# A change to a kernel

A Trainium2 kernel in Tile. Each change is traced through the code before it is run; then its result is given, and at the end why.

## The inputs

From the reference program:

~~~python
D_MODEL = 2048
BATCH = 1
SEQ = 256
DEPTH = 2
CHUNK = 64
LEFT_CHUNKS = 8
BAND = (LEFT_CHUNKS + 1) * CHUNK
HEAD_DIM = 128
N_HEADS_TOTAL = D_MODEL // HEAD_DIM
N_HEADS_MEM = 4
N_HEADS_MAIN = N_HEADS_TOTAL - N_HEADS_MEM
W_MAIN = N_HEADS_MAIN * HEAD_DIM
W_MEM = N_HEADS_MEM * HEAD_DIM
N_MEM = 256
D_FF = 4 * D_MODEL
REL_CLIP = 256
Q_BLOCK = 128
N_A = DEPTH // 2
N_B = DEPTH - N_A
EPS = 1e-6
kernel_name = "yoco_chunked_relpos_stickbreaking_memory_block"
_drawn_inputs = setup_inputs
def setup_inputs(seed: int = 0) -> dict:
    key = jax.random.key(seed)
    ks = jax.random.split(key, 16)
    f32 = jnp.float32
    nrm = lambda k, shape, s: jax.random.normal(k, shape, f32) * s
    gain = lambda k, shape: 1.0 + 0.05 * jax.random.normal(k, shape, f32)
    return {
        "x": nrm(ks[0], (BATCH, SEQ, D_MODEL), 1.0),
        "mem": nrm(ks[1], (BATCH, N_MEM, D_MODEL), 1.0),
        "norm_attn": gain(ks[2], (DEPTH, D_MODEL)),
        "norm_mem": gain(ks[3], (DEPTH, D_MODEL)),
        "norm_mlp": gain(ks[4], (DEPTH, D_MODEL)),
        "w_in_a": nrm(ks[5], (N_A, D_MODEL, 3 * W_MAIN + W_MEM), D_MODEL ** -0.5),
        "qk_gain_a": gain(ks[6], (N_A, 2, HEAD_DIM)),
        "rel_bias": nrm(ks[7], (N_A, 2 * REL_CLIP + 1, N_HEADS_MAIN), 0.1),
        "norm_kv": gain(ks[8], (D_MODEL,)),
        "w_kv_shared": nrm(ks[9], (D_MODEL, 2 * W_MAIN), D_MODEL ** -0.5),
        "w_q_b": nrm(ks[10], (N_B, D_MODEL, W_MAIN + W_MEM), D_MODEL ** -0.5),
        "w_mem_kv": nrm(ks[11], (DEPTH, D_MODEL, 2 * W_MEM), D_MODEL ** -0.5),
        "qk_gain_mem": gain(ks[12], (DEPTH, 2, HEAD_DIM)),
        "w_o": nrm(ks[13], (DEPTH, D_MODEL, D_MODEL), D_MODEL ** -0.5),
        "w_mlp_in": nrm(ks[14], (DEPTH, D_MODEL, D_FF), D_MODEL ** -0.5),
        "w_mlp_out": nrm(ks[15], (DEPTH, D_FF, D_MODEL), D_FF ** -0.5),
    }
def setup_inputs(seed=0):
    import zlib
    import numpy as np
    out = dict(_drawn_inputs(seed))
    spreads = {}
    factors = {'norm_attn': 3.75,
     'norm_mem': 8.0,
     'qk_gain_a': 5.636,
     'rel_bias': 4.152,
     'norm_kv': 2.882,
     'qk_gain_mem': 8.0}
    for name, (base, spread) in spreads.items():
        noise = np.random.default_rng([zlib.crc32(name.encode()), seed]).standard_normal(out[name].shape)
        drawn = base * np.exp(spread * noise) if base else spread * noise
        out[name] = __import__('jax').numpy.asarray(drawn.astype(out[name].dtype))
    for name, factor in factors.items():
        out[name] = (out[name] * factor).astype(out[name].dtype)
    return out
~~~

## The kernel

This version passes the check below. Parts that the changes do not touch are left out, as marked.

~~~python
from collections import deque
from contextlib import ExitStack
import concourse.bass as bass
import concourse.tile as tile
from concourse import mybir
from concourse.masks import make_identity
from concourse._compat import with_exitstack
F32 = mybir.dt.float32
F32R = mybir.dt.float32r
AF = mybir.ActivationFunctionType
ALU = mybir.AluOpType
AX = mybir.AxisListType
PSUM = bass.MemoryType.PSUM
P = 128
D = 2048
T = 256
KT = D // P
NH = 12
NM = 4
HD = 128
FF = 8192
NCH = FF // D
EPS = 1e-6
QSCALE = HD ** -0.5
MASKED = -3.0e38
REL = 513
G_ATTN0, G_ATTN1, G_MEM0, G_MEM1, G_MLP0, G_MLP1, G_KV = (16 * i for i in range(7))
G_QK = 7 * 16
N_SMALL = G_QK + 6
WO_ORDER = [12, 13, 14, 15] + list(range(12))
AHEAD = 3
FIRST = 4
FIRST_UP = 2
WARM_UP = 10
THREE, FOUR = (0, 2, 4), (0, 2, 4, 6)
SEVEN = [
# ... lines 37 to 39 left out
def group_order(sevens):
    others = [(j, col) for col in "12" for j in range(KT // 2) if j not in sevens]
    behind = (1, 2, 3) if len(sevens) == 3 else (1, 2)
    steps = []
    for j in sevens:
        for i in range(4):
            steps.append((j, i))
            if i in behind:
                steps.append(others.pop(0))
    return steps + others
class InOrder:
    def __init__(self, tc, engine):
        self._tc, self._engine = tc, engine
    def __getattr__(self, name):
        fn = getattr(self._engine, name)
        def call(*args, **kwargs):
            return self._tc.keep_in_program_order(fn(*args, **kwargs))
        return call
class Gathered:
    def __init__(self, ap):
        self.ap = ap
class Sevenfold:
    def __init__(self, left, right):
        self.sides = (left, right)
        self.raw = None
        self.step = 0
class Engines:
    def __init__(self, tc):
        nc = tc.nc
        self.tensor = InOrder(tc, nc.tensor)
        self.vector, self.scalar, self.gpsimd, self.sync = nc.vector, nc.scalar, nc.gpsimd, nc.sync
# ... lines 71 to 88 left out
):
    nc = Engines(tc)
    const = ctx.enter_context(tc.tile_pool(name="const", bufs=1))
    raws = ctx.enter_context(tc.tile_pool(name="raws", bufs=6))
    his = ctx.enter_context(tc.tile_pool(name="his", bufs=4))
    los = ctx.enter_context(tc.tile_pool(name="los", bufs=5))
    acts = ctx.enter_context(tc.tile_pool(name="acts", bufs=2))
    grp = ctx.enter_context(tc.tile_pool(name="grp", bufs=13))
    wide = ctx.enter_context(tc.tile_pool(name="wide", bufs=7))
    nar = ctx.enter_context(tc.tile_pool(name="nar", bufs=6))
    tiny = ctx.enter_context(tc.tile_pool(name="tiny", bufs=4))
    ps_mm = ctx.enter_context(tc.tile_pool(name="ps_mm", bufs=4, space=PSUM))
    ps_s = ctx.enter_context(tc.tile_pool(name="ps_s", bufs=2, space=PSUM))
    ps_t = ctx.enter_context(tc.tile_pool(name="ps_t", bufs=1, space=PSUM))
    ps_y = ctx.enter_context(tc.tile_pool(name="ps_y", bufs=1, space=PSUM))
    nc.scalar.preload_act_table_set("natural_log_exp_and_others")
    zeros = wide.tile([P, P], F32, name="zeros", tag="wide")
    nc.vector.memset(zeros[:], 0.0)
    cold = ps_s.tile([P, 512], F32, name="cold", tag="s")
    for _ in range(WARM_UP):
        nc.tensor.matmul(cold[:, :P], zeros[:], zeros[:], start=True, stop=True)
    sm = const.tile([P, N_SMALL], F32, name="sm")
    ident = const.tile([P, P], F32, name="ident")
    make_identity(tc.nc, ident[:])
    neg_ones = const.tile([P, P], F32, name="neg_ones")
    nc.gpsimd.memset(neg_ones[:], -1.0)
    neg_tri = wide.tile([P, P], F32, name="neg_tri", tag="wide")
# ... lines 116 to 119 left out
    neg_tri_r = const.tile([P, P], F32R, name="neg_tri_r")
    nc.scalar.copy(neg_tri_r[:], neg_tri[:])
    neg_half = const.tile([P, 4], F32, name="neg_half")
# ... lines 123 to 126 left out
    def parts(raw, hi, lo, shared=False):
        n = 256 if shared else raw.shape[-1]
        nc.scalar.copy(hi[:, :n], raw[:, :n])
        if shared:
            nc.vector.tensor_copy(hi[:, n:], raw[:, n:])
        nc.vector.tensor_tensor(lo, raw, hi.bitcast(F32), op=ALU.subtract)
    def prepare_pair(load, split):
        i = state["next"]
        state["next"] = i + 2
        units = [
            (
                stream[n],
                raws.tile([P, 1024], F32, name=f"raw{n}", tag="raw"),
                his.tile([P, 1024], F32R, name=f"hi{n}", tag="hi"),
                los.tile([P, 1024], F32R, name=f"lo{n}", tag="lo"),
# ... lines 142 to 155 left out
    def prepare_seven(i, seven):
        if seven.step == 0:
            seven.raw = []
            for n, ap in enumerate(seven.sides):
                raw = raws.tile([P, 1024], F32, name=f"raw{i}_{n}", tag="raw")
                nc.sync.dma_start(raw[:].rearrange("p (o x) -> p o x", o=4), ap)
                seven.raw.append(raw[:].rearrange("p (o k n) -> p k o n", o=4, k=2))
        left, right = seven.raw
        b11, b21, b12, b22 = left[:, 0], left[:, 1], right[:, 0], right[:, 1]
        hi = his.tile([P, 1024], F32R, name=f"hi{i}", tag="hi")
        lo = los.tile([P, 1024], F32R, name=f"lo{i}", tag="lo")
        hi4 = hi[:].rearrange("p (k o n) -> p k o n", o=4, k=2)
        lo4 = lo[:].rearrange("p (k o n) -> p k o n", o=4, k=2)
        src = left if seven.step in (0, 3) else right
        if seven.step == 1:
            src, hi4, lo4 = b22, hi4[:, 0], lo4[:, 0]
# ... lines 172 to 179 left out
        seven.step += 1
        prepared.append((hi, lo))
    def prepare():
        i = state["next"]
        if i >= len(stream):
            return
        state["next"] = i + 1
        if isinstance(stream[i], Sevenfold):
            prepare_seven(i, stream[i])
            return
        raw = raws.tile([P, 1024], F32, name=f"raw{i}", tag="raw")
        hi = his.tile([P, 1024], F32R, name=f"hi{i}", tag="hi")
        lo = los.tile([P, 1024], F32R, name=f"lo{i}", tag="lo")
        if isinstance(stream[i], Gathered):
            nc.sync.dma_start(raw[:].rearrange("p (o x) -> p o x", o=4), stream[i].ap)
            turned = raw[:].rearrange("p (o k n) -> p k o n", o=4, k=2)
            hi4 = hi[:].rearrange("p (k o n) -> p k o n", o=4, k=2)
            lo4 = lo[:].rearrange("p (k o n) -> p k o n", o=4, k=2)
            nc.scalar.copy(hi4, turned)
            nc.vector.tensor_tensor(lo4, turned, hi4.bitcast(F32), op=ALU.subtract)
            prepared.append((hi, lo))
            return
        nc.sync.dma_start(raw[:], stream[i])
        parts(raw[:], hi[:], lo[:])
        prepared.append((hi, lo))
    def weights(held=0):
        while len(prepared) < AHEAD + 1 - held and state["next"] < len(stream):
            prepare()
        return prepared.popleft()
    waiting = deque()
    active = []
    clock = {"slot": 0, "last": -99}
    def start_side(g):
        active.append(g)
    def queue_side(g, gap):
        waiting.append((g, gap, clock["slot"] + 5))
    def slot():
        clock["slot"] += 1
        if waiting and clock["slot"] >= max(clock["last"] + waiting[0][1], waiting[0][2]):
            active.append(waiting.popleft()[0])
            clock["last"] = clock["slot"]
        for g in list(active):
            try:
                next(g)
            except StopIteration:
                active.remove(g)
    def finish_side():
        while waiting or active:
            slot()
    def mm(o, lhs, rhs, start, stop):
        nc.tensor.matmul(o, lhs, rhs, start=start, stop=stop)
    width = {"last": "narrow"}
    def tile_by_tokens(banks, act, unit, k2, kt, early=False):
        hi, lo = unit
        h512 = hi[:, k2 * 512 : (k2 + 1) * 512]
        l512 = lo[:, k2 * 512 : (k2 + 1) * 512]
        steps = []
        for m in range(2):
            a_hi = act[:, kt, m * P : (m + 1) * P]
            a_lo = act[:, kt, T + m * P : T + (m + 1) * P]
            steps.append((0, banks[m][:], a_hi, h512, kt == 0, False))
            steps.append((2, banks[m][:], a_hi, l512, False, False))
            steps.append((1, banks[m][:], a_lo, h512, False, kt == KT - 1))
        if early:
            steps.sort(key=lambda step: step[0])
        for step in steps:
            mm(*step[1:])
    def unit_by_tokens(banks, act, half):
        unit = weights()
        for k2 in range(2):
            tile_by_tokens(banks, act, unit, k2, 2 * half + k2)
    def tokens_major(act, evacuate):
        banks = [ps_mm.tile([P, 512], F32, name="acc", tag="acc") for _ in range(2)]
        width["last"] = "wide"
        for half in range(8):
            unit_by_tokens(banks, act, half)
            if half == 7:
                evacuate(banks)
            slot()
    def first_two(act, evacuate_a, evacuate_b):
        a = [ps_s.tile([P, 512], F32, name="accs", tag="s") for _ in range(2)]
        b = [ps_mm.tile([P, 512], F32, name="acc", tag="acc") for _ in range(2)]
        for half in range(2):
            units = [weights(), weights(held=1)]
            for k2 in range(2):
                for banks, unit in zip((a, b), units):
                    tile_by_tokens(banks, act, unit, k2, 2 * half + k2, True)
                slot()
        for half in range(2, 8):
            unit_by_tokens(a, act, half)
            if half == 7:
                evacuate_a(a)
            slot()
            unit_by_tokens(b, act, half)
            if half == 7:
                evacuate_b(b)
            slot()
    def wide_ones(bank, hi, act, order, start, stop):
        for k8 in range(8):
            w = slice(k8 * P, (k8 + 1) * P)
            nc.tensor.matmul(
                bank[:], hi[:, w], act[:, order[k8], :], start=start and k8 == 0,
                stop=stop and k8 == 7, skip_group_check=True,
            )
        width["last"] = "wide"
    def narrow_ones(bank, lo, act, order, start, stop):
        for k8 in range(8):
            w = slice(k8 * P, (k8 + 1) * P)
            nc.tensor.matmul(
                bank[:, T:], lo[:, w], act[:, order[k8], :T], start=start and k8 == 0,
                stop=stop and k8 == 7, skip_group_check=True,
            )
        width["last"] = "narrow"
    def half_unit(bank, act, order, first, last):
        hi, lo = weights()
        if width["last"] == "wide":
            wide_ones(bank, hi, act, order, first, False)
            narrow_ones(bank, lo, act, order, False, last)
        else:
            narrow_ones(bank, lo, act, order, first, False)
            wide_ones(bank, hi, act, order, False, last)
    def last_tile(act, evacuate_early, evacuate):
        bank = ps_mm.tile([P, 512], F32, name="acc", tag="acc")
        bank2 = ps_mm.tile([P, 512], F32, name="acc", tag="acc")
# ... lines 304 to 307 left out
        evacuate_early(bank)
        slot()
        narrow_ones(bank2, lo0, act, range(8), True, False)
        narrow_ones(bank2, lo1, act, range(8, KT), False, True)
        evacuate(bank2)
        slot()
    def features_major(act, evacuate, order=tuple(range(KT))):
        bank = ps_mm.tile([P, 512], F32, name="acc", tag="acc")
        hi0, lo0 = weights()
        hi1, lo1 = weights(held=1)
        parts = [(wide_ones, (hi0, hi1)), (narrow_ones, (lo0, lo1))]
        if width["last"] == "narrow":
            parts.reverse()
        for i, (ones_of, (w0, w1)) in enumerate(parts):
            if i == 1:
                slot()
            ones_of(bank, w0, act, order[:8], i == 0, False)
            ones_of(bank, w1, act, order[8:], False, i == 1)
        evacuate(bank)
        slot()
    def two_tiles(act, evacuates, order=tuple(range(KT))):
        banks = [ps_mm.tile([P, 512], F32, name="acc", tag="acc") for _ in range(2)]
        units = [weights(held=i) for i in range(4)]
        kinds = [(wide_ones, 0), (narrow_ones, 1)]
        if width["last"] == "narrow":
            kinds.reverse()
        for i, (ones_of, part) in enumerate(kinds):
            if i == 1 and part == 1:
                prepare()
            for b in range(2):
                for h in range(2):
                    ones_of(
                        banks[b], units[2 * b + h][part], act, order[8 * h : 8 * h + 8],
                        i == 0 and h == 0, i == 1 and h == 1,
                    )
                    if i == 1 and len(prepared) < AHEAD + 1:
                        prepare()
                if i == 1:
                    evacuates[b](banks[b])
                slot()
    def halves_first(act, n, evacuate, order=tuple(range(KT)), between=None):
        banks = []
        for _ in range(n):
            bank = ps_mm.tile([P, 512], F32, name="acc", tag="acc")
            half_unit(bank, act, order[:8], True, False)
            banks.append(bank)
            slot()
        if between is not None:
            between()
            width["last"] = "narrow"
        for i in range(n):
            half_unit(banks[i], act, order[8:], False, True)
            evacuate(i, banks[i])
            slot()
    def low_part(bank):
        low = nar.tile([P, T], F32, name="low", tag="nar")
        nc.scalar.copy(low[:], bank[:, T:])
        return low
    def pin(ins, pinned=True):
        if pinned:
            tc.keep_in_program_order(ins)
    def split_scaled(dst, kt, src, gain, pinned=False):
        g = sm[:, gain + kt : gain + kt + 1]
        pin(nc.scalar.activation(dst[:, kt, :T], src, AF.Copy, scale=g), pinned)
        pin(
            nc.vector.scalar_tensor_tensor(
                out=dst[:, kt, T:], in0=src, scalar=g, in1=dst[:, kt, :T].bitcast(F32),
                op0=ALU.mult, op1=ALU.subtract,
            ),
            pinned,
        )
    def split_psum(dst, kt, src):
        nc.scalar.copy(dst[:, kt, :T], src)
        nc.vector.tensor_tensor(
            dst[:, kt, T:], src, dst[:, kt, :T].bitcast(F32), op=ALU.subtract
        )
    def add_square(acc, src, first, pinned=False):
        if first:
            pin(nc.gpsimd.tensor_tensor(acc[:], src, src, op=ALU.mult), pinned)
        else:
            sq = nar.tile([P, T], F32, name="sq", tag="nar")
            pin(nc.gpsimd.tensor_tensor(sq[:], src, src, op=ALU.mult), pinned)
            nc.gpsimd.tensor_tensor(acc[:], acc[:], sq[:], op=ALU.add)
    def chunk_squares(acc, chunk, c, pinned=False):
        sq = grp.tile([P, 1024], F32, name="sqc", tag="g4")
        pin(nc.scalar.activation(sq[:], chunk, AF.Square), pinned)
        yield
        pin(nc.vector.tensor_tensor(sq[:, :512], sq[:, :512], sq[:, 512:], op=ALU.add), pinned)
        part = acc[:] if c == 0 else sq[:, :T]
        pin(nc.vector.tensor_tensor(part, sq[:, :T], sq[:, T:512], op=ALU.add), pinned)
        if c > 0:
            pin(nc.vector.tensor_tensor(acc[:], acc[:], part, op=ALU.add), pinned)
        yield
    def all_squares(acc, chunks, gap, pinned=False):
        for c in range(4):
            yield from chunk_squares(acc, chunks(c), c, pinned)
            for _ in range(gap):
                yield
    def square_sum(name):
        return const.tile([P, T], F32, name=name, tag="sqsum", bufs=2)
    def token_stats(acc, name):
        ps = ps_y.tile([P, 512], F32, name="stat", tag="y")
        for m in range(2):
            mm(ps[:, 2 * m : 2 * m + 2], acc[:, m * P : (m + 1) * P], neg_ones[:, 0:2], True, True)
        ms = const.tile([P, 4], F32, name=f"ms_{name}")
# ... lines 413 to 415 left out
        r = const.tile([P, 4], F32, name=f"r_{name}")
        nc.gpsimd.tensor_tensor(r[:], ms[:], neg_half[:], op=ALU.pow)
        eps_ms = const.tile([P, 4], F32, name=f"em_{name}")
        nc.vector.tensor_scalar_mul(eps_ms[:], ms[:], EPS)
        return r, eps_ms
    def spread(r, scale, name):
        ps = ps_y.tile([P, 512], F32, name="spread", tag="y")
        for m in range(2):
            dg = nar.tile([P, P], F32, name="dg", tag="nar")
            nc.vector.tensor_scalar_mul(dg[:], ident[:], r[:, 2 * m : 2 * m + 1])
            mm(ps[:, m * P : (m + 1) * P], neg_ones[:], dg[:], True, True)
        rb = nar.tile([P, T], F32, name=f"rb_{name}", tag="bias", bufs=6)
        nc.vector.tensor_scalar_mul(rb[:], ps[:, :T], -1.0)
        rbs = nar.tile([P, T], F32, name=f"rbs_{name}", tag="bias", bufs=6)
        nc.vector.tensor_scalar_mul(rbs[:], rb[:], scale)
        return rb, rbs
    def token_inverse(acc, name):
        ps = ps_y.tile([P, 512], F32, name="stat", tag="y")
        for m in range(2):
            mm(ps[:, 2 * m : 2 * m + 2], acc[:, m * P : (m + 1) * P], neg_ones[:, 0:2], True, True)
        r2 = const.tile([P, 4], F32, name=f"c2_{name}")
        nc.vector.tensor_scalar(
            r2[:], ps[:, 0:4], -1.0 / D, EPS, op0=ALU.mult, op1=ALU.add
        )
        nc.vector.reciprocal(r2[:], r2[:])
        return r2
    def inverse_square(acc, name):
        ps = ps_y.tile([P, 512], F32, name="inv", tag="y")
        mm(ps[:, :T], neg_ones[:], acc[:], True, True)
        r2 = const.tile([P, T], F32, name=f"r2_{name}", tag="r2")
        nc.vector.tensor_scalar(r2[:], ps[:, :T], -1.0 / D, EPS, op0=ALU.mult, op1=ALU.add)
        nc.vector.reciprocal(r2[:], r2[:])
        return r2
    def normed_heads(banks, eps_ms, gain, dst, wait=2):
        def half(m):
            sq = wide.tile([P, 512], F32, name="sqw", tag="wide")
            nc.scalar.activation(sq[:], banks[m][:], AF.Square)
            ss = tiny.tile([P, 4], F32, name="ss", tag="t4", bufs=8)
            nc.vector.tensor_reduce(
                ss[:], sq[:].rearrange("p (h d) -> p h d", d=HD), AX.X, ALU.add
            )
            ms = tiny.tile([P, 4], F32, name="msq", tag="t4", bufs=8)
            nc.vector.tensor_scalar(
                ms[:], ss[:], 1.0 / HD, eps_ms[:, 2 * m : 2 * m + 1], op0=ALU.mult, op1=ALU.add
            )
            s = tiny.tile([P, 4], F32, name="sroot", tag="t4", bufs=8)
            nc.gpsimd.tensor_tensor(s[:], ms[:], neg_half[:], op=ALU.pow)
            qn = wide.tile([P, 512], F32, name="qn", tag="wide")
            nc.vector.tensor_tensor(
                qn[:].rearrange("p (h d) -> p h d", d=HD),
                banks[m][:].rearrange("p (h d) -> p h d", d=HD),
                s[:].unsqueeze(2).to_broadcast([P, 4, HD]),
                op=ALU.mult,
            )
            return qn
        def side():
            qns = [half(0), half(1)]
            for _ in range(wait):
                yield
            for m in range(2):
                yield
                tp = ps_t.tile([P, 512], F32, name="tp", tag="t")
                for j in range(4):
                    nc.tensor.transpose(
                        tp[:, j * P : (j + 1) * P], qns[m][:, j * P : (j + 1) * P], ident[:]
                    )
                nc.scalar.activation(
                    dst.rearrange("p (h t) -> p h t", t=T)[:, :, m * P : (m + 1) * P],
                    tp[:].rearrange("p (h t) -> p h t", t=P),
                    AF.Copy,
                    scale=gain,
                )
        g = side()
        next(g)
        start_side(g)
    def value_heads(banks, r, dst):
        for m in range(2):
            nc.scalar.activation(
                dst[:, m * 512 : (m + 1) * 512], banks[m][:], AF.Copy,
                scale=r[:, 2 * m : 2 * m + 1],
            )
    def heads4(name):
        return grp.tile([P, 1024], F32, name=name, tag="g4")
    def soft_tail(p, spans, rs, vt, j, y, head, ready=None, lag=1, by_quadrants=False):
        for m, (lo, hi) in enumerate(spans):
            nc.vector.tensor_scalar_mul(p[:, lo:hi], p[:, lo:hi], rs[:, m : m + 1])
        n = spans[-1][1]
        blocks = []
        for m, (lo, hi) in enumerate(spans):
            for k in range((hi - lo) // P):
                blocks.append((k, m, lo + k * P))
        blocks.sort()
        for _ in range(lag):
            yield
        pt = wide.tile([P, 512], F32, name="pt", tag="wide")
        if by_quadrants:
            src = p[:, :n].rearrange("p (m k x) -> p k m x", m=2, x=P) if n == 4 * P else (
                p[:, :n].rearrange("p (b x) -> p b x", x=P)
            )
            for a in range(4):
                for b in range(4):
                    i_ = src[32 * a : 32 * a + 32, ..., 32 * b : 32 * b + 32]
                    o_ = pt[32 * b : 32 * b + 32, :n]
                    if n == 4 * P:
                        o_ = o_.rearrange("p (k m x) -> p k m x", m=2, x=P)
                    else:
                        o_ = o_.rearrange("p (b x) -> p b x", x=P)
                    nc.vector.transpose(o_[..., 32 * a : 32 * a + 32], i_)
                yield
        else:
            tp = ps_t.tile([P, 512], F32, name="tp", tag="t")
            for i, (k, m, c) in enumerate(blocks):
                nc.tensor.transpose(tp[:, i * P : (i + 1) * P], p[:, c : c + P], ident[:])
            nc.scalar.copy(pt[:, :n], tp[:, :n])
        for _ in range(lag):
            yield
        while ready is not None and clock["slot"] < ready.get("v", clock["slot"] + 1) + j:
            yield
        yp = ps_y.tile([P, 512], F32, name="yp", tag="y")
        n0 = sum(1 for b in blocks if b[0] == 0) * P
        v0 = vt[:, j * HD : (j + 1) * HD]
        v1 = vt[:, 512 + j * HD : 512 + (j + 1) * HD]
        mm(yp[:, :T], v0, pt[:, :n0], True, False)
        mm(yp[:, T - (n - n0) : T], v1, pt[:, n0:n], False, True)
        split_psum(y, head, yp[:, :T])
    def mem_head(qm, km, vm, j, y, lag, by_quadrants=False):
        s = ps_s.tile([P, 512], F32, name="s", tag="s")
        k = km[:, j * T : (j + 1) * T]
        for m in range(2):
            q = qm[:, j * T + m * P : j * T + (m + 1) * P]
            mm(s[:, m * T : (m + 1) * T], q, k, True, True)
        nmax = tiny.tile([P, 2], F32, name="nmax", tag="t2", bufs=8)
        nc.vector.tensor_reduce(
            nmax[:], s[:].rearrange("p (m k) -> p m k", k=T), AX.X, ALU.max, negate=True
        )
        p = wide.tile([P, 512], F32, name="p", tag="wide")
        sums = tiny.tile([P, 2], F32, name="sums", tag="t2", bufs=8)
        for m in range(2):
            nc.scalar.activation(
                p[:, m * T : (m + 1) * T], s[:, m * T : (m + 1) * T], AF.Exp,
                bias=nmax[:, m : m + 1], accum_out=sums[:, m : m + 1],
            )
        rs = tiny.tile([P, 2], F32, name="rs", tag="t2", bufs=8)
        nc.vector.reciprocal(rs[:], sums[:])
        for _ in range(lag):
            yield
        yield from soft_tail(p, [(0, T), (T, 2 * T)], rs, vm, j, y, NH + j, None, lag, by_quadrants)
    def band_head(qt, kt_, vt, j, head, y, ready, lag):
        bias = nar.tile([P, T], F32, name="bias", tag="bias", bufs=6)
        nc.sync.dma_start(
            bias[:],
            bass.AP(tensor=rel.tensor, offset=rel.offset + head * REL + 129, ap=[[1, P], [1, T]]),
        )
        nc.gpsimd.memset(bias[0:64, 0:64], MASKED)
        yield
        s = ps_s.tile([P, 512], F32, name="s", tag="s")
        q0 = qt[:, j * T : j * T + P]
        q1 = qt[:, j * T + P : (j + 1) * T]
        mm(s[:, 0:P], q0, kt_[:, j * T : j * T + P], True, True)
        mm(s[:, P : P + T], q1, kt_[:, j * T : (j + 1) * T], True, True)
        ns = wide.tile([P, 512], F32, name="ns", tag="wide")
        nmax = tiny.tile([P, 2], F32, name="nmax", tag="t2", bufs=8)
        for m, (lo, hi) in enumerate([(0, P), (P, P + T)]):
            n = hi - lo
            nc.vector.tensor_tensor_reduce(
                out=ns[:, lo:hi], in0=s[:, lo:hi], in1=bias[:, n - 1 :: -1] if n < T else bias[:, ::-1],
                scale=-1.0, scalar=-MASKED, op0=ALU.add, op1=ALU.min,
                accum_out=nmax[:, m : m + 1],
            )
        p = ns
        sums = tiny.tile([P, 2], F32, name="sums", tag="t2", bufs=8)
        for m, (lo, hi) in enumerate([(0, P), (P, P + T)]):
            nc.scalar.activation(
                p[:, lo:hi], ns[:, lo:hi], AF.Exp, bias=nmax[:, m : m + 1], scale=-1.0,
                accum_out=sums[:, m : m + 1],
            )
        rs = tiny.tile([P, 2], F32, name="rs", tag="t2", bufs=8)
        nc.vector.reciprocal(rs[:], sums[:])
        for _ in range(lag):
            yield
        yield from soft_tail(p, [(0, P), (P, P + T)], rs, vt, j, y, head, ready, lag, head < 8)
    def strict(t):
        v = t.rearrange("p (b t) -> p b t", t=P)[:, 0:3:2, :]
        nc.gpsimd.affine_select(
            out=v, in_=v, pattern=[[0, 2], [1, P]], compare_op=ALU.is_gt, fill=0.0, base=0,
            channel_multiplier=-1,
        )
    def stick_head(q, kt_, vt, j, head, y, lags):
        N = T + P
        z = ps_s.tile([P, 512], F32, name="z", tag="s")
        def zmm(o, lhs, rhs, start, stop):
            nc.tensor.matmul(o, lhs, rhs, start=start, stop=stop, skip_group_check=True)
        k0 = kt_[:, j * T : j * T + P]
        k1 = kt_[:, j * T + P : (j + 1) * T]
        zmm(z[:, :T], k0, q[:], True, False)
        zmm(z[:, T:N], k1, q[:, P:], False, True)
        e = wide.tile([P, 512], F32, name="e", tag="wide")
        nc.scalar.activation(e[:, :N], z[:, :N], AF.Abs)
        nc.scalar.activation(e[:, :N], e[:, :N], AF.Exp, scale=-1.0)
        nc.scalar.activation(e[:, :N], e[:, :N], AF.Ln, bias=1.0)
        sp = wide.tile([P, 512], F32, name="sp", tag="wide")
        nc.vector.scalar_tensor_tensor(
            out=sp[:, :N], in0=z[:, :N], scalar=0.0, in1=e[:, :N], op0=ALU.max, op1=ALU.add
        )
        strict(sp[:, :N])
        sp_hi = wide.tile([P, 512], F32R, name="sp_hi", tag="wide")
        nc.scalar.copy(sp_hi[:, :N], sp[:, :N])
        sp_lo = wide.tile([P, 512], F32R, name="sp_lo", tag="wide")
        nc.vector.tensor_tensor(
            sp_lo[:, :N], sp[:, :N], sp_hi[:, :N].bitcast(F32), op=ALU.subtract
        )
        for _ in range(lags[0]):
            yield
        zmm(z[:, :N], neg_tri_r[:], sp_hi[:, :N], False, False)
        zmm(z[:, :N], neg_tri_r[:], sp_lo[:, :N], False, False)
        zmm(z[:, P:T], neg_ones[:], sp[:, T:N], False, True)
        a = wide.tile([P, 512], F32, name="a", tag="wide")
        nc.scalar.activation(a[:, :N], z[:, :N], AF.Exp)
        strict(a[:, :N])
        for _ in range(lags[1]):
            yield
        yp = ps_y.tile([P, 512], F32, name="yp", tag="y")
        mm(yp[:, :T], vt[:, j * HD : (j + 1) * HD], a[:, :T], True, False)
        mm(yp[:, P:T], vt[:, 512 + j * HD : 512 + (j + 1) * HD], a[:, T:N], False, True)
        split_psum(y, head, yp[:, :T])
    def new_act(name):
        return acts.tile([P, KT, 2 * T], F32R, name=name, tag="act")
    def load_tokens(src, name, queue):
        chunks = []
        for c in range(4):
            t = heads4(f"{name}{c}")
            pin(queue.dma_start(t[:], src[c]))
            chunks.append(t)
        return lambda kt, n=1: chunks[kt // 4][:, (kt % 4) * T : (kt % 4 + n) * T]
    def wide_group(w):
        stream.extend(w[h] for h in range(8))
# ... lines 652 to 659 left out
    def wo_stream(l):
        first = range(FIRST)
        for h in range(2):
            for o in first:
                stream.append(w_o[l, o, h])
        for o in range(FIRST, KT):
            for h in range(2):
                stream.append(w_o[l, o, h])
    def by_features(l, c, g):
        return l == 1 and c == NCH - 1 and g == 3
    def mlp_stream(l):
        for c in range(NCH):
            n = FIRST_UP if c == 0 else 0
            for h in range(2):
                for f in range(n):
                    stream.append(w_up[l, c * KT + f, h])
            for f in range(n, KT):
                for h in range(2):
                    stream.append(w_up[l, c * KT + f, h])
            def unit(g, j):
                ap = w_down[l, 4 * g : 4 * g + 4, 2 * c + j // 4]
                ap = ap[:, :, 256 * (j % 4) : 256 * (j % 4) + 256]
                return ap.rearrange("o p x -> p o x")
            for n, sevens in enumerate(SEVEN[l][c]):
                for j, step in group_order(sevens):
                    sides = [unit(2 * n + i, j) for i in range(2)]
                    if step == 0:
                        seven = Sevenfold(*sides)
                    stream.append(Gathered(sides["12".index(step)]) if step in ("1", "2") else seven)
            for g in range(2, 4) if c == NCH - 1 else ():
                if by_features(l, c, g):
                    for o in range(4 * g, 4 * g + 4):
                        for h in range(2):
                            stream.append(w_down[l, o, 2 * c + h])
                    continue
                stream.extend(Gathered(unit(g, j)) for j in range(KT // 2))
# ... lines 696 to 699 left out
    wide_group(w_qm[0])
    for h in range(NH):
        for u in range(2):
            stream.append(w_kv_k[h, u])
    for h in range(NH):
        for u in range(2):
            stream.append(w_q[h, u])
    wo_stream(1)
    mlp_stream(1)
    def spaced(fn, n, per, start=0):
        for i in range(start, n, per):
            for k in range(i, min(i + per, n)):
                fn(k)
            yield
    def delayed(g, n):
        for _ in range(n):
            yield
        yield from g
    def later(fn, n):
        def side():
            for _ in range(n):
                yield
            fn()
            yield
        start_side(side())
    mem_c = [heads4(f"memc{c}") for c in range(4)]
    def mem(kt):
        return mem_c[kt // 4][:, (kt % 4) * T : (kt % 4 + 1) * T]
    mg0 = new_act("mg0")
    mem_sq = square_sum("mem_sq")
    def mem_split(kt):
        split_scaled(mg0, kt, mem(kt), G_MEM0)
    def mem_first(kt):
        nc.sync.dma_start(mem(kt), mem_t[0, :, kt * T : (kt + 1) * T])
        if kt == 0:
            nc.sync.dma_start(sm[:], small)
    prepare_pair(mem_first, mem_split)
    prepare_pair(mem_first, mem_split)
    def mem_load(n):
        c = slice(n % 2 * 512, n % 2 * 512 + 512)
        nc.sync.dma_start(mem_c[n // 2][:, c], mem_t[n // 2, :, c])
# ... lines 741 to 744 left out
    start_side(delayed(all_squares(mem_sq, lambda c: mem_c[c][:], 1, True), 5))
    mg1 = new_act("mg1")
    def mem_again(kt):
        split_scaled(mg1, kt, mem(kt), G_MEM1, True)
    start_side(delayed(spaced(mem_again, 7, 1), 8))
    start_side(delayed(spaced(mem_again, KT, 2, start=7), 15))
    gq = const.tile([P, 3], F32, name="gq")
    def scale_gains():
        for i in range(3):
            g = sm[:, G_QK + 2 * i : G_QK + 2 * i + 1]
            pin(nc.vector.tensor_scalar_mul(gq[:, i : i + 1], g, QSCALE))
    later(scale_gains, 10)
    mstat = {}
    xg = None
    xs = None
    def mem_stat_side():
        mstat["r"], mstat["em"] = token_stats(mem_sq, "mem")
        yield
    start_side(delayed(mem_stat_side(), 17))
    km, vm = [], []
    for l, mg in enumerate((mg0, mg1)):
        if l == 1:
            xg = new_act("xg")
            start_side(
                delayed(spaced(lambda kt: split_scaled(xg, kt, xs(kt), G_ATTN0, True), KT, 1), 4)
            )
        k_ = heads4(f"km{l}")
        km.append(k_)
        vm.append(heads4(f"vm{l}"))
        g = G_QK + 2 * (1 + l) + 1
        def keys(b, wait, k_=k_, g=g):
            late = 2 + wait
            later(lambda: normed_heads(b, mstat["em"], sm[:, g : g + 1], k_[:], late), wait)
        if l == 0:
            first_two(
                mg,
                lambda b: later(lambda: value_heads(b, mstat["r"], vm[0]), 5),
                lambda b: keys(b, 2),
            )
            xs = load_tokens(x_t, "xc", nc.sync)
            x_sq = square_sum("x_sq")
            start_side(delayed(all_squares(x_sq, lambda c: xs(4 * c, 4), 1, True), 10))
        else:
            tokens_major(mg, lambda b: keys(b, 0))
            tokens_major(mg, lambda b: value_heads(b, mstat["r"], vm[1]))
    def out_proj(l, y, resid, done):
        def evac(o, bank):
            low = low_part(bank)
            r = resid(o)
            low2 = nar.tile([P, T], F32, name="low2", tag="nar")
            nc.gpsimd.tensor_tensor(low2[:], low[:], r, op=ALU.add)
            nc.vector.tensor_tensor(r, bank[:, :T], low2[:], op=ALU.add)
            done(o)
        halves_first(y, FIRST, evac, WO_ORDER, finish_side)
        for o in range(FIRST, KT, 2):
            two_tiles(y, [lambda b, i=i: evac(i, b) for i in (o, o + 1)], WO_ORDER)
    def mlp(l, xg_, sq, h, done):
# ... lines 802 to 804 left out
        def summed(m, g):
            return sums[2 * m + g // 2][:, (g % 2) * 512 : (g % 2 + 1) * 512]
        extra = [heads4(f"e{l}_{i}") for i in range(3)]
        def product_sum(i, n):
            return extra[i][:, n * 512 : (n + 1) * 512]
        def turned(g, then):
            for o in (4 * g, 4 * g + 2):
                yield
                tp = ps_t.tile([P, 512], F32, name="tp", tag="t")
# ... lines 814 to 820 left out
                nc.vector.tensor_tensor(h(o, 2), tp[:], h(o, 2), op=ALU.add)
                if then is not None:
                    then(o)
                    then(o + 1)
# ... lines 825 to 837 left out
        def product(bank, a, w, count):
            for lhs, rhs in ((a[0], w[0]), (a[0], w[1]), (a[1], w[0])):
                mm(bank[:], lhs, rhs, count[0] == 0, count[0] == count[1] - 1)
                count[0] += 1
        def pair_group(c, n, hid, factors, staged=None):
            banks = {q: ps_mm.tile([P, 512], F32, name="acc", tag="acc") for q in ("11", "21", "12", "22")}
            banks.update((q, ps_s.tile([P, 512], F32, name="acc", tag="s")) for q in ("p1", "p5"))
            banks["p6"] = ps_t.tile([P, 512], F32, name="acc", tag="t")
            banks["p7"] = ps_y.tile([P, 512], F32, name="acc", tag="y")
            sevens = len(SEVEN[l][c][n])
            counts = {q: [0, 3 * sevens] for q in banks}
            for q in ("11", "21", "12", "22"):
                counts[q][1] = 6 * (KT // 2 - sevens) + (3 * sevens if q != "22" else 0)
            sums_of = {
                "11": [summed(0, 2 * n)], "21": [summed(1, 2 * n)],
# ... lines 853 to 856 left out
            def add(q, a, w):
# ... lines 858 to 861 left out
                if staged is not None and q in ("12", "22", "p1", "p5", "p6", "p7"):
                    copy = wide.tile([P, 512], F32, name="copy", tag="wide")
# ... lines 864 to 866 left out
                for dst in sums_of[q]:
                    if c == 0 and q not in ("11", "p6"):
                        nc.scalar.copy(dst, src)
                    else:
                        nc.vector.tensor_tensor(dst, src, dst, op=ALU.add)
            def tokens(kt, m):
                return [hid[:, kt, i * T + m * P : i * T + (m + 1) * P] for i in range(2)]
            def part(unit, k2):
                return [x[:, k2 * 512 : (k2 + 1) * 512] for x in unit]
            for j, step in group_order(SEVEN[l][c][n]):
                w = weights()
                if step in ("1", "2"):
                    for m in range(2):
                        for k2 in range(2):
                            add(f"{m + 1}{step}", tokens(2 * j + k2, m), part(w, k2))
                    slot()
                    continue
                s = factors[j]
# ... lines 885 to 892 left out
                if step in (1, 3):
                    slot()
        began = clock["slot"]
        for c in range(NCH):
            hid = new_act(f"hid{l}_{c}")
            squares = {}
            factors = {}
            def finish(f, hid=hid, squares=squares, factors=factors, c=c):
# ... lines 901 to 905 left out
                )
                if f % 2 == 0 or f // 2 not in SEVEN[l][c][-1]:
                    return
                s12 = nar.tile([P, T], F32, name="s12", tag="bias", bufs=6)
                s34 = nar.tile([P, T], F32, name="s34", tag="bias", bufs=6)
# ... lines 911 to 920 left out
                if f // 2 < 6:
                    s_hi = wide.tile([P, 512], F32R, name="s_hi", tag="wide")
                    s_lo = wide.tile([P, 512], F32R, name="s_lo", tag="wide")
                for i, s in enumerate((s12, s34)):
                    if f // 2 < 6:
                        hi, lo = (x[:, i * T : (i + 1) * T] for x in (s_hi, s_lo))
                    else:
                        hi, lo = (
                            nar.tile([P, T], F32R, name=name, tag="bias", bufs=6)[:]
# ... lines 930 to 934 left out
            def up(f, bank, c=c, squares=squares, finish=finish):
                early = c == 0 and f < 4
                low = low_part(bank)
                t = nar.tile([P, T], F32, name="up", tag="nar")
                nc.vector.tensor_tensor(t[:], bank[:, :T], low[:], op=ALU.add)
                if early:
                    a = wide.tile([P, T], F32, name="upsq", tag="wide")
                else:
                    a = nar.tile([P, T], F32, name="upsq", tag="nar")
# ... lines 944 to 947 left out
                if early:
                    later(lambda: finish(f), began + 11 + f - clock["slot"])
                else:
                    finish(f)
            n = FIRST_UP if c == 0 else 0
            halves_first(xg_, n, up)
            for f in range(n, KT, 2):
                two_tiles(xg_, [lambda b, i=i: up(i, b) for i in (f, f + 1)])
            if c < NCH - 1:
                pair_group(c, 0, hid, factors)
                staged = None if c == 0 else []
                pair_group(c, 1, hid, factors, staged)
                def add_second(staged=staged, c=c):
                    for i, (dst, src) in enumerate(staged or ()):
                        nc.vector.tensor_tensor(dst, dst, src, op=ALU.add)
                        if i % 2 == 1:
                            yield
                    if c == NCH - 2:
                        yield from merged(1)
                        if l == 1:
                            yield from turned(3, None)
                start_side(add_second())
                continue
            staged = [] if l == 1 else None
            def merge_first(staged=staged):
                for i, (dst, src) in enumerate(staged or ()):
                    nc.vector.tensor_tensor(dst, dst, src, op=ALU.add)
                    if i % 2 == 1:
                        yield
                yield from merged(0)
                yield from turned(0, done)
                yield
                yield from turned(1, done)
            pair_group(c, 0, hid, factors, staged)
            start_side(merge_first())
            def down(o, bank):
                low = low_part(bank)
                t = nar.tile([P, T], F32, name="dn", tag="nar")
                nc.vector.tensor_tensor(t[:], bank[:, :T], low[:], op=ALU.add)
                nc.gpsimd.tensor_tensor(h(o), h(o), t[:], op=ALU.add)
                done(o)
            def down_early(o, bank):
                low = low_part(bank)
                nc.gpsimd.tensor_tensor(low[:], low[:], h(o), op=ALU.add)
                nc.vector.tensor_tensor(h(o), bank[:, :T], low[:], op=ALU.add)
            def down_last(o, bank):
                nc.vector.tensor_tensor(h(o), bank[:, T:], h(o), op=ALU.add)
                done(o)
            def group(g, banks):
                for m in range(2):
                    nc.vector.tensor_tensor(
                        summed(m, g), banks[m][:], summed(m, g), op=ALU.add
                    )
                start_side(turned(g, done))
            for g in range(2, 4):
                if not by_features(l, c, g):
                    tokens_major(hid, lambda b, g=g: group(g, b))
                    continue
                for o in range(4 * g, 4 * g + 4):
                    if o == KT - 1:
                        last_tile(
                            hid, lambda b, o=o: down_early(o, b), lambda b, o=o: down_last(o, b)
                        )
                    else:
                        features_major(hid, lambda b, o=o: down(o, b))
    def x_stat_side():
        for _ in range(5):
            yield
        mstat["xr"], mstat["xem"] = token_stats(x_sq, "x")
    start_side(x_stat_side())
    qm = heads4("qm0")
    tokens_major(xg, lambda b: normed_heads(b, mstat["xem"], gq[:, 1:2], qm[:]))
    y = new_act("y0")
    for j in range(NM):
        queue_side(mem_head(qm, km[0], vm[0], j, y, 2, True), 5)
    for i in range(3):
        q_, k_, v_ = heads4(f"q{i}"), heads4(f"k{i}"), heads4(f"v{i}")
# ... lines 1025 to 1027 left out
        )
        ready = {}
        for j in range(4):
            queue_side(band_head(q_, k_, v_, j, 4 * i + j, y, ready, 1), 5 if i < 2 else 1)
        def values(b, v_=v_, ready=ready):
            value_heads(b, mstat["xr"], v_)
            ready["v"] = clock["slot"] + 2
        tokens_major(xg, values)
    def stored(src, name):
        return load_tokens(src, name, nc.scalar)
    h = stored(x_t, "h")
    mg = {}
    def after_attn(l, gain):
        mg["xg"] = new_act(f"mlpx{l}")
        mg["sq"] = square_sum(f"mlpsq{l}")
        def done(o):
            split_scaled(mg["xg"], o, h(o), gain)
            add_square(mg["sq"], h(o), o == 0)
        return done
    out_proj(0, y, h, after_attn(0, G_MLP0))
    kvx = {}
    def to_b(o):
        if o == 0:
            kvx["xg"] = new_act("kvx")
            kvx["sq"] = square_sum("kvsq")
        split_scaled(kvx["xg"], o, h(o), G_KV)
        add_square(kvx["sq"], h(o), o == 0)
    mlp(0, mg["xg"], mg["sq"], h, to_b)
    qx = new_act("qx")
    start_side(spaced(lambda kt: split_scaled(qx, kt, h(kt), G_ATTN1, True), KT, 1))
    bst = {}
    def b_stat_side():
        for _ in range(6):
            yield
        bst["r"], bst["em"] = token_stats(kvx["sq"], "b")
        yield
        yield
        bst["rb"], bst["rbs"] = spread(bst["r"], QSCALE, "b")
    start_side(b_stat_side())
    vb, kb = [], []
    for g in range(3):
        v_ = heads4(f"vb{g}")
        tokens_major(kvx["xg"], lambda b: value_heads(b, bst["r"], v_))
        vb.append(v_)
    def scaled(bank, dst, rb):
        low = low_part(bank)
        t = nar.tile([P, T], F32, name="sc", tag="nar")
        nc.vector.tensor_tensor(t[:], bank[:, :T], low[:], op=ALU.add)
        nc.gpsimd.tensor_tensor(dst, t[:], rb[:], op=ALU.mult)
    qm = heads4("qm1")
    tokens_major(qx, lambda b: normed_heads(b, bst["em"], gq[:, 2:3], qm[:], 4))
    for g in range(3):
        kb.append(heads4(f"kb{g}"))
    keys_b = [kb[hd // 4][:, (hd % 4) * T : (hd % 4 + 1) * T] for hd in range(NH)]
    for hd in range(0, NH, 2):
        two_tiles(
            kvx["xg"], [lambda b, i=i: scaled(b, keys_b[i], bst["rb"]) for i in (hd, hd + 1)]
        )
    y = new_act("y1")
    for hd in range(NH):
        q = nar.tile([P, T], F32, name=f"qb{hd}", tag="bias", bufs=6)
        features_major(qx, lambda b: scaled(b, q[:], bst["rbs"]))
        wait, *lags = (1, 2, 2) if hd < NH - 2 else (0, 2, 2) if hd < NH - 1 else (0, 2, 1)
        start_side(delayed(stick_head(q, kb[hd // 4], vb[hd // 4], hd % 4, hd, y, lags), wait))
        if hd in (1, 3, 5, 7):
            j = hd // 2
            start_side(mem_head(qm, km[1], vm[1], j, y, 2))
    out_proj(1, y, h, after_attn(1, G_MLP1))
    def store(o):
        nc.sync.dma_start(out[o], h(o))
    mlp(1, mg["xg"], mg["sq"], h, store)
def _columns(v):
    return v.reshape(KT, P).T
def _wide(w):
    k, n = w.shape
    return w.reshape(8, 2, P, n // 512, 512).transpose(3, 0, 2, 1, 4).reshape(n // 512, 8, P, 1024)
def _narrow(w, order=None):
    k, n = w.shape
    t = w.reshape(k // P, P, n // P, P)
    if order is not None:
        t = t[order]
    return t.reshape(k // 1024, 8, P, n // P, P).transpose(3, 0, 2, 1, 4).reshape(n // P, k // 1024, P, 1024)
def _tokens(x):
    return x.T.reshape(4, 4, P, T).transpose(0, 2, 1, 3).reshape(4, P, 1024)
def kernel(**inputs):
    import numpy as np
    import concourse.bacc as bacc
    from concourse.bass_utils import run_bass_kernel_spmd
    a = {k: np.asarray(v) for k, v in inputs.items()}
    W = NH * HD
    small = np.concatenate(
        [_columns(a["norm_attn"][0]), _columns(a["norm_attn"][1])]
        + [_columns(a["norm_mem"][0]), _columns(a["norm_mem"][1])]
        + [_columns(a["norm_mlp"][0]), _columns(a["norm_mlp"][1]), _columns(a["norm_kv"])]
        + [a["qk_gain_a"][0].T, a["qk_gain_mem"][0].T, a["qk_gain_mem"][1].T],
        axis=1,
    )
    kv = a["w_kv_shared"]
    given = {
        "x_t": _tokens(a["x"][0]),
        "mem_t": _tokens(a["mem"][0]),
# ... lines 1129 to 1142 left out
    args = [
        nc.dram_tensor(k, v.shape, mybir.dt.from_np(v.dtype), kind="ExternalInput").ap()
        for k, v in given.items()
    ]
    out = nc.dram_tensor("out_t", (KT, P, T), F32, kind="ExternalOutput").ap()
# ... lines 1148 to 1150 left out
    got = np.asarray(r.results[0]["out_t"])
    return np.ascontiguousarray(got.reshape(D, T).T)[None]
~~~

## The check

Each version is built for the chip and then run in the instruction-level simulator with its race detector on. The run must end, and the outputs must be finite and agree with the reference within bounds. A version can fail by a data race, a semaphore race, a deadlock, NaN or inf, wrong values, a read of memory that it has not written, or a refusal by the build. The simulator fills memory that was never written with NaN and refuses most reads of bytes that still belong to an earlier tile. Tile gives a tile its slot at its first write; tiles of one tag take their slots in the order in which the code first writes them, while other ready work may be reordered; a deadlock over slots is found when the kernel is built.

## Change 1, to the kernel above

~~~diff
--- before.py
+++ after.py
@@ -1091,7 +1091,7 @@
         start_side(delayed(stick_head(q, kb[hd // 4], vb[hd // 4], hd % 4, hd, y, lags), wait))
         if hd in (1, 3, 5, 7):
             j = hd // 2
-            start_side(mem_head(qm, km[1], vm[1], j, y, 2))
+            start_side(mem_head(qm, km[1], vm[1], j, y, 2, True))
     out_proj(1, y, h, after_attn(1, G_MLP1))
     def store(o):
         nc.sync.dma_start(out[o], h(o))
~~~

### Trace

1. The diff has one hunk. In the layer-1 loop over `hd`, `mem_head(qm, km[1], vm[1], j, y, 2)` gains a seventh argument `True`, which is `by_quadrants`. Four heads are affected (hd = 1, 3, 5, 7, so j = 0..3). In `soft_tail` the transposes move from TensorE into a `tp` tile (pool `ps_t`, tag "t", one PSUM bank) plus a ScalarE copy, to 16 VectorE `transpose` calls from `p` to `pt`, both in pool `wide`, tag "wide", 7 slots.

2. Argument binding. `def mem_head(qm, km, vm, j, y, lag, by_quadrants=False)` takes lag=2 and by_quadrants=True. The call passes on `soft_tail(p, [(0, T), (T, 2 * T)], rs, vm, j, y, NH + j, None, lag, by_quadrants)`: ready=None, lag=2, by_quadrants=True. The names line up.

3. Are the shapes and placement right? spans = (0,256),(256,512), so n = 512 = 4*P and the first branch is taken. `src = p[:, :n].rearrange("p (m k x) -> p k m x", m=2, x=P)` has column m*256 + k*128 + x. The output view is "(k m x)": column k*256 + m*128 + x. The block list sorts by (k, m, column): (0,0,0), (0,1,256), (1,0,128), (1,1,384), so the TensorE path puts them at i = 0..3, which is k*2+m. Both layouts agree.

4. Run the loops. a=0,b=0: source partitions 0..31, x 0..31; destination partitions 0..31, x 0..31. a=1,b=2: source partitions 32..63, x 64..95; destination partitions 64..95, x 32..63. a=3,b=3: 96..127 both ways. Element (32a+r, 32b+s) lands at (32b+s, 32a+r) if each 32x32 block is transposed. The 16 pairs cover all of `pt[:, :512]`, so the later matmuls read no unwritten bytes.

5. Is the operand legal on VectorE? Each operand is 32 partitions by [2,2,32] float32 in SBUF. The Trainium skill states that the Vector transpose works on 32x32 blocks from SBUF to SBUF. Layer 0 issues exactly this form with the same shapes: `mem_head(qm, km[0], vm[0], j, y, 2, True)` has lag 2 and the same spans. The operand forms are therefore identical instructions, and the type of `pt` and `p` is F32 in both. One input per instruction, so the two-input quadrant hang on VectorE does not apply.

6. Timing of yields. The loop `for a in range(4)` yields once per a, four extra yields per head. Old life from the transpose: lag 2, transpose, lag 2, matmuls. New: lag 2, four yields, lag 2. Each head finishes four slots later. `pt` and `p` are held longer while `stick_head` also takes "wide" tiles: e, sp, sp_hi, sp_lo, a. Does this make a slot cycle?

7. First-write order is code order per tag. `pt` is first written at a=0 and its last read is the `yp` matmul, about six slots later. Tiles first written between: from one stick head, e, sp, sp_hi, sp_lo, a, i.e. five per hd. Each `features_major` calls `slot()` twice, so heads start every 2 slots. Six slots cover three heads, hence about 15 wide tiles on 7 slots, with `pt` held. With rotation by order, the eighth tile after `pt` needs a slot; whether a slot is any freed one or `pt`'s own decides the matter.

8. If a later tile needs `pt`'s slot, its write waits for the `yp` matmul, which is later on TensorE, kept in program order by `InOrder`. A cycle needs a TensorE instruction traced before that `yp` matmul which depends on the waiting tile. Stick matmuls `zmm(z[:, :N], neg_tri_r[:], sp_hi...)` are such instructions: they sit between the two in program order.

9. Count. mem side at hd=1 starts after stick_head of hd=1. Let mem's first run be slot 0: scores, `p` write. Slot 2: scale, into soft_tail. Slot 4: `pt`, a=0. a=1..3 at 5, 6, 7; slot 8 ends the fourth yield and begins lag; slot 10: `yp`. Stick(h) begins at 1+2(h-1) offsets: stick fronts at slots 1, 3, 5, 7, 9, each first writing e, sp, sp_hi, sp_lo; `a` two slots later.

10. Wide writes after `pt` at slot 4 (before `yp` at slot 10): fronts at 5, 7, 9 give 12, `a` at 5, 7, 9 gives 3, and mem heads j+1 (slot 4 p) and j+2 (slot 8) add p and pt. Under allocation from a free pool, live tiles at peak are `pt`, next head's p and pt, and a front's sp, sp_hi, sp_lo, e, a. The page on the scheduler says slots come from the free pool, so a freed slot of any tile serves.

11. Peak at slot 9: `pt_j`; `p_{j+1}` (slot 4) and its `pt` (slot 8); `p_{j+2}` (slot 8). That is four. `p_{j+1}` dies after the a=3 transposes at slot 11. The slot-9 front needs e, sp, sp_hi, sp_lo: e dies once sp is made. The front's e, sp, sp_hi, sp_lo plus `a` of the preceding head exceed seven by one at sp_lo, and the freeing event is `yp` of head j at slot 10. The front's own zmm comes at slot 11, later on TensorE, so there is no cycle here.

12. Does the later finish matter to a reader of `y`? `out_proj(1, y, ...)` calls `halves_first(y, FIRST, evac, WO_ORDER, finish_side)`. WO_ORDER begins 12, 13, 14, 15, 0, 1, 2, 3, so the first halves read `y` head 15 before `between()` runs `finish_side`.

13. Head 15 is j=3, started after hd=7. Features_major for hd = 8..11 gives 8 slots; call them 0..7. By step 9 the new `yp` and `split_psum(y, 15, ...)` run at relative slot 10. The old sequence had them at slot 6, inside the loop. `out_proj` starts after slot 7: half_unit 0 is traced before slot 8, half_unit 1 before slot 9, half_unit 2 before slot 10. All three read `act[:, 15, :]` with head 15 unwritten. j=2 finishes at relative slot 6, in time.

14. Tile draws dependencies from the order in which accesses are traced, so these matmuls get no wait on the later write. `y1` comes from `acts` with two slots, so that region holds bytes of an earlier tile that `y1` never wrote.

15. Ranking: the slot pressure closes; the read of head 15 before its write is fixed by the trace order on every schedule. The forecast is a refused read of unwritten or stale bytes, ahead of any NaN or wrong value it would cause.

Verdict before the run: it reads memory that it has not written, or goes out of bounds (chance of passing: 4 in 100).

### Result

The version read memory that it had not written, or went out of bounds.

~~~text
RuntimeError: Attempt to read data for sbuf tensor y1_11913 (id: 2119) accessed memory that's potentially conflicting with
  - kvx_10299 (line 642, id: 1849)
~~~

## Trying a fix

Step 13 found it, with step 14: the refused `y1_11913` bytes are head 15's, and kvx_10299, with which they conflict, is the earlier `acts` tile; line 642 and id 1849 are its own, id 2119 is `y1`'s. A repair must trace head 15's `split_psum` within the last eight slots.

~~~diff
--- before.py
+++ after.py
@@ -1092,5 +1092,5 @@
         if hd in (1, 3, 5, 7):
             j = hd // 2
-            start_side(mem_head(qm, km[1], vm[1], j, y, 2, True))
+            start_side(mem_head(qm, km[1], vm[1], j, y, 1, True))
     out_proj(1, y, h, after_attn(1, G_MLP1))
     def store(o):
~~~

Lag 1 removes three yields and keeps the quadrant transposes. Counting from 0, head 15's `yp` moves from slot 10 to slot 7, the last before `out_proj`; head 14 ends earlier. The margin is zero. The new risk is `wide`: around the front of hd = 10, `pt` makes eight live tiles against seven slots, so `sp_lo` waits. The next memory `yp` frees a slot without needing that `sp_lo`, so no cycle is expected. Chance of passing: 87 in 100.

The patched version passed the check.

The run confirms that lag 1 passes the check; the patched version was not run on a chip. It cures the fault: head 15's write is now traced before the reads, and the quadrant transposes stay. It gives up three waiting slots in all four memory heads, though the count requires them of head 15 alone, and leaves no spare slot. The "must" before the run was too strict: starting j=3 at least three slots earlier, or calling `finish_side` before `out_proj` (untested), would also trace the write before the reads. The pass also shows no slot deadlock in `wide`.

## Why change 1 failed

The rule comes from the code's trace order and the refused read: a read traced first gets no wait on a later write, and `finish_side` runs only between the two rounds of half units. Before the change the write fell at slot 6, inside the hd loop, and that protected these lines.

A chip would be harmed too (not run): those matmuls precede the `yp` matmul on TensorE, which the Trainium skill says completes matmuls in program order, so they multiply stale data.

The trace in hindsight. The forecast was right, and steps 12 to 14 decided it. Step 10 is loose to the point of false: "j+2 (slot 8) add p and pt" counts a `pt` that is first written at slot 12, after the `yp` at slot 10; step 11 has the right set of four. Step 7 is off by one: under rotation over seven slots, the seventh tile after `pt`, not the eighth, would take `pt`'s slot. The doubt of steps 7 to 11 over a cycle in tag "wide" is settled for the build, since the failing version reached a read in the simulator. No step rested on left-out lines.

To carry over. When a change delays the writes of a generator whose result is consumed outside it (added yields, longer lags, a later start), or moves up a read of that result, count its last write in slots against the first traced read, and check whether the flush (`finish_side` here) comes before that read.
